# A change to a kernel

A Trainium2 kernel in Tile. Each change is traced through the code before it is run; then its result is given, and at the end why.

## The inputs

From the reference program:

~~~python
D_MODEL = 1024
BATCH = 1
SEQ = 1024
DEPTH = 1
DEC_BATCH = 8
DEC_SEQ = 1
PAST_LEN = 4096
PAGE_SIZE = 128
MIX_WIDTH = D_MODEL
MLA_HEADS = 8
MLA_HEAD_DIM = 64
ROPE_DIM = 32
KV_LORA = D_MODEL // 4
ATTN_WIDTH = MLA_HEADS * MLA_HEAD_DIM
CONV_CH = MIX_WIDTH - ATTN_WIDTH
CONV_K = 31
CONV_STATE = CONV_K - 1
MEM_TOKENS = 256
MEM_HEADS = 4
MEM_HEAD_DIM = D_MODEL // MEM_HEADS
D_FF = 4 * D_MODEL
Q_BLOCK = 128
ROPE_BASE = 10000.0
LN_EPS = 1e-5
ALPHA = (2.0 * DEPTH) ** 0.25
BETA = (8.0 * DEPTH) ** -0.25
Q_COLS = MLA_HEADS * (MLA_HEAD_DIM + ROPE_DIM)
IN_COLS = Q_COLS + KV_LORA + ROPE_DIM + 2 * CONV_CH
MLA_SCALE = (MLA_HEAD_DIM + ROPE_DIM) ** -0.5
MEM_SCALE = MEM_HEAD_DIM ** -0.5
kernel_name = 'hymba_mla_conformer_deepnorm_decoder_step'
_first_inputs = setup_inputs
_narrow_inputs = setup_inputs
~~~

The reference program's inputs, by name, type and shape:

~~~text
x_prompt: float32 [1, 1024, 1024]
x_sample: float32 [8, 1, 1024]
cache_ckv: float32 [1, 320, 128, 256]
cache_krope: float32 [1, 320, 128, 32]
state_conv: float32 [1, 8, 30, 512]
cache_mem_k: float32 [1, 8, 256, 4, 256]
cache_mem_v: float32 [1, 8, 256, 4, 256]
page_table: int32 [8, 32]
mem_prompt: float32 [1, 256, 1024]
w_in: float32 [1, 1024, 2080]
kv_norm_g: float32 [1, 256]
w_uk: float32 [1, 256, 8, 64]
w_uv: float32 [1, 256, 8, 64]
conv_w: float32 [1, 31, 512]
conv_b: float32 [1, 512]
conv_ln_g: float32 [1, 512]
conv_ln_b: float32 [1, 512]
w_o: float32 [1, 1024, 1024]
ln1_g: float32 [1, 1024]
ln1_b: float32 [1, 1024]
w_xq: float32 [1, 1024, 1024]
w_xk: float32 [1, 1024, 1024]
w_xv: float32 [1, 1024, 1024]
w_xo: float32 [1, 1024, 1024]
ln2_g: float32 [1, 1024]
ln2_b: float32 [1, 1024]
w_up: float32 [1, 1024, 4096]
w_down: float32 [1, 4096, 1024]
ln3_g: float32 [1, 1024]
ln3_b: float32 [1, 1024]
~~~

## The kernel

This version passes the check below. Parts that the changes do not touch are left out, as marked.

~~~python
from contextlib import ExitStack
import numpy as np
import concourse.bass as bass
import concourse.tile as tile
from concourse import bass_isa, mybir
from concourse._compat import with_exitstack
F32 = mybir.dt.float32
F32R = mybir.dt.float32r
BF16 = mybir.dt.bfloat16
I32 = mybir.dt.int32
AF = mybir.ActivationFunctionType
ALU = mybir.AluOpType
# ... lines 13 to 15 left out
P = 128
D = 1024
KD = D // P
S = 1024
NTL = S // P
DB = 8
NT = S + DB
CH = NT // 3
H = 8
HD = 64
RD = 32
QD = HD + RD
LAT = 256
CC = 512
NCT = CC // P
# ... lines 31 to 33 left out
MHD = 256
FF = 4096
NF = FF // P
# ... lines 37 to 51 left out
HT = NT // 2
TCH = ((0, 252), (252, HT))
NPAIR = NF // 2
KG = 2
NBLOCK = 2
# ... lines 57 to 96 left out
def decoder_step(ctx: ExitStack, tc: tile.TileContext, I: dict, O: dict):
    nc = tc.nc
    V, A, G, T = nc.vector, nc.scalar, nc.gpsimd, nc.tensor
    def pool(name, bufs=1, side="left", space=None):
# ... lines 101 to 105 left out
    class Banks:
# ... lines 107 to 109 left out
        def tile(self, shape, dtype, tag, name):
            b = self.of[tag].pop(0)
            self.of[tag].append(b)
            bank_order.remove(b)
            bank_order.append(b)
            return bank_pool.tile(shape, dtype, tag=f"bank{b}", bufs=1, name=name)
    def ff(ap):
        return ap.bitcast(F32)
    def cast(eng, dst, src):
        if eng == "a":
            return A.copy(dst, src)
        if eng == "v":
            return V.tensor_copy(dst, src)
        return G.tensor_scalar(dst, src, 1.0, 1.0, op0=ALU.mult, op1=ALU.mult)
    def lows(eng, dst, src, hi):
        return (V if eng == "v" else G).tensor_tensor(dst, src, ff(hi), op=ALU.subtract)
# ... lines 126 to 131 left out
    SP = 32
    def sample_rows(pool_, XH, XL):
        xs = pool_.tile([P, KD, SP + DB], F32R, name="xs")
        G.memset(ff(xs), 0.0)
        V.tensor_copy(xs[:, :, 0:DB], XH[:, :, S:NT])
        V.tensor_copy(xs[:, :, SP:], XL[:, :, S:NT])
        return xs
    def mm2(out, l, rh, rl, start, stop):
        T.matmul(out[:SP + DB], l, rh, start=start, stop=False)
        T.matmul(out[:SP + DB], l, rl, start=False, stop=stop)
    kp = ctx.enter_context(pool("const"))
    ident = kp.tile([P, P], F32, name="ident")
    nc.sync.dma_start(ident, I["k_ident"])
# ... lines 145 to 168 left out
    with ExitStack() as c1:
# ... lines 170 to 175 left out
        def to_T(src, rows, dh, dl, c0, he="a", le="v"):
# ... lines 177 to 189 left out
        utail, usn = mix[:CONV_S, 2, :CC], mix[SP:SP + DB, 2, :CC]
        wp = c1.enter_context(pool("w1", side="right"))
        WCOL = LAT + RD
        def load_w(cols, apart=False):
            parts, c = [], 0
            for a, n in cols:
                parts.append((c, a, n))
                c += n
            raws, hs_, ls_ = [], [], []
            for g in range(2):
                raws.append(wp.tile([P, 4, WCOL], F32, tag="raw", bufs=2, name="wraw"))
                hs_.append(wp.tile([P, 4, WCOL], F32R, tag="wh", bufs=4, name="wh"))
                ls_.append(wp.tile([P, 4, WCOL], F32R, tag="wl", bufs=4, name="wl"))
            for ps_ in [[p] for p in reversed(parts)] if apart else [parts]:
                for g in range(2):
                    for c, a, n in ps_:
                        nc.sync.dma_start(
                            raws[g][:, :, c:c + n],
                            I["w_in"][0, g * 512:(g + 1) * 512, a:a + n].rearrange("(k p) c -> p k c", p=P))
# ... lines 209 to 214 left out
        def load_x(tiles):
            for i in tiles:
                rows = P if i < NTL else DB
                xin = p0.tile([P, D], F32, tag="xin", bufs=4, name="xin")
                src = I["x_prompt"][0, i * P:(i + 1) * P, :] if i < NTL else I["x_sample"].rearrange("b t d -> (b t) d")
                nc.sync.dma_start(xin[:rows], src)
                to_T(xin, rows, XH, XL, i * P)
        def small_loads():
            for n, nm in enumerate(("conv_b", "conv_ln_g", "conv_ln_b")):
                nc.sync.dma_start(cvec[:, n, :], I[nm].rearrange("o (c p) -> p (o c)", p=P))
            nc.sync.dma_start(rope.rearrange("p a b c -> p (a b c)"), I["k_rope"])
            nc.sync.dma_start(kvg, I["kv_norm_g"].rearrange("o c -> (o c)").partition_broadcast(P))
            poff = p0.tile([P, 5], F32, name="poff")
            nc.sync.dma_start(poff, I["k_poff"])
            pexp = p0.tile([NPG, P], F32, name="pexp")
            nc.sync.dma_start(pexp, I["k_pexp"])
            pti = p0.tile([NPG, DB], I32, name="pti")
            nc.sync.dma_start(pti, I["page_table"].rearrange("b g -> g b"))
# ... lines 233 to 239 left out
            nc.sync.dma_start(cwn, I["conv_w"].rearrange("o k c -> (o k) c"))
# ... lines 241 to 244 left out
            stn = I["state_conv"].rearrange("o b k c -> (o b k) c")
# ... lines 246 to 262 left out
        for ct in range(NCT):
            wh, wl = w_next if ct == 0 else glu_w(ct)
            u = up.tile([P, CK - 1 + NT], F32, tag="u", bufs=4, name="u")
            us_.append(u)
            V.memset(u[:, 0:CK - 1], 0.0)
            for c in range(3):
# ... lines 269 to 273 left out
                for dst, w0 in ((pb, P), (pa, 0)):
                    for k in range(KD):
                        mm3(dst, wh(k, slice(w0, w0 + P)), wl(k, slice(w0, w0 + P)), XH[:, k, cols], XL[:, k, cols],
                            k == 0, k == KD - 1)
                sg = wp.tile([P, CH], F32, tag="tmp", bufs=2, name="sg")
# ... lines 279 to 291 left out
        nc.sync.dma_start(O["new_conv_s"][0, :, 0:CK - 2, :], I["state_conv"][0, :, 1:CK - 1, :])
# ... lines 293 to 306 left out
        xs = sample_rows(wp, XH, XL)
        wh, wl = load_w([(C0, LAT + RD)])
        for i in range(NTL + 1):
            rows, c0 = (P, i * P) if i < NTL else (DB, S)
            dst = cn[:, i, :] if i < NTL else cs
# ... lines 312 to 318 left out
            if i == NTL:
                ts = wp.tile([P, WCOL], F32, tag="tmp", bufs=2, name="ts")
                A.copy(ts[:DB], t[SP:SP + DB])
                V.tensor_tensor(ts[:DB], t[:DB], ts[:DB], op=ALU.add)
                t = ts
            sq = wp.tile([P, LAT], F32, tag="tmp", bufs=2, name="sq")
            ss = wp.tile([P, 1], F32, tag="ss", bufs=2, name="ss")
            A.activation(sq[:rows], t[:rows, 0:LAT], AF.Square, accum_out=ss[:rows])
            r = rstd_of(wp, ss[:rows], rows, 1.0 / LAT, "rs")
            A.copy(dst[:rows, LAT:], t[:rows, LAT:])
            V.scalar_tensor_tensor(dst[:rows, 0:LAT], t[:rows, 0:LAT], r[:rows], kvg[:rows], op0=ALU.mult, op1=ALU.mult)
            tmp = wp.tile([P, 1, RD], F32, tag="rt", bufs=2, name="rt")
            rotate(G, dst[:rows, None, LAT:], 1, tmp[:rows], rows, i)
            if i < NTL:
                nc.sync.dma_start(O["new_ckv_p"][0, 0, c0:c0 + P, :], dst[:, 0:LAT])
                nc.sync.dma_start(O["new_krope_p"][0, 0, c0:c0 + P, :], dst[:, LAT:])
            else:
                nc.sync.dma_start(O["new_ckv_s"][0, :, 0, :], dst[:, 0:LAT])
                nc.sync.dma_start(O["new_krope_s"][0, :, 0, :], dst[:, LAT:])
        for un in range(3):
            wh, wl = load_w([(un * 256, 256)])
            for i in range(NTL + 1):
                rows, c0 = (P, i * P) if i < NTL else (DB, S)
                dst = qn[:, i, :] if i < NTL else qs
# ... lines 343 to 350 left out
                A.copy(dst[:rows, cols], t[:rows] if i < NTL else t[SP:SP + DB])
                if i == NTL:
                    V.tensor_tensor(dst[:, cols], t[:DB], dst[:, cols], op=ALU.add)
                if un == 2:
                    tmp = wp.tile([P, H, RD], F32, tag="tmp", bufs=2, name="rtq")
                    rotate(V, dst[:rows].rearrange("p (h c) -> p h c", c=QD)[:, :, HD:], H, tmp[:rows], rows, i)
        for ct, u in enumerate(us_):
            cut = (512, 512, 256, 256)[ct]
            if cut:
                acc = mixC[:, ct, 0:cut]
                G.tensor_scalar(acc, u[:, 0:cut], convw[:, ct, 0:1], cvec[:, 0, ct:ct + 1], op0=ALU.mult, op1=ALU.add)
                for j in range(1, CK):
                    w = wp.tile([P, S // 2], F32, tag="tap", bufs=2, name="tap")
# ... lines 364 to 374 left out
        rows, c0 = (P, i * P) if i < NTL else (DB, S)
# ... lines 376 to 394 left out
    with ExitStack() as c3:
# ... lines 396 to 398 left out
        nc.sync.dma_start(mf, I["k_mask"])
        def lat_weights(nm):
            raw = ap_.tile([P, 2, H * HD], F32, tag="pr", bufs=5, name=nm + "raw")
            nc.sync.dma_start(raw, I[nm].rearrange("o (k p) h d -> p (o k) (h d)", p=P))
            wh = ap_.tile([P, 2, H * HD], F32R, name=nm + "h")
            wl = ap_.tile([P, 2, H * HD], F32R, name=nm + "l")
            split(wh, wl, raw, "p", "v")
# ... lines 406 to 430 left out
        def values(h4):
            v = ap_.tile([P, NTL, 4, 2, HD], F32R, tag="vhl", bufs=1, name="vhl")
            hc = slice(h4 * 4 * HD, (h4 + 1) * 4 * HD)
            for i in range(NTL):
                t = ps.tile([P, 4, HD], F32, tag="pv", name="tv")
                tf = t.rearrange("p a b -> p (a b)")
                for k in range(2):
                    ic = slice(i * P, (i + 1) * P)
                    mm3(tf, LH[:, k, ic], LL[:, k, ic], uvh[:, k, hc], uvl[:, k, hc], k == 0, k == 1)
                split(v[:, i, :, 0, :], v[:, i, :, 1, :], t)
            vhl[h4] = v
        def keys(h):
            for g in range(2):
                t = ps.tile([P, 512], F32, tag="pv", name="tk")
                cols = slice(g * 512, (g + 1) * 512)
                hc = slice(h * HD, (h + 2) * HD)
                for k in range(2):
                    mm3(t, ukh[:, k, hc], ukl[:, k, hc], LH[:, k, cols], LL[:, k, cols], k == 0, k == 1)
# ... lines 449 to 464 left out
        def scores(h, i):
# ... lines 466 to 473 left out
            for b in range(nbk):
# ... lines 475 to 482 left out
                scs.append((sc, n))
# ... lines 484 to 495 left out
        def weights(h, i):
# ... lines 497 to 520 left out
            if i % 4 == 3:
                o = os_.pop((h, g))
                dst = mixA[(h % 2) * HD:(h % 2 + 1) * HD, h // 2, g * 512:(g + 1) * 512]
                mla_end.append(A.copy(dst, o[HD:]))
                V.tensor_tensor(dst, o[:HD], dst, op=ALU.add)
# ... lines 526 to 554 left out
    with ExitStack() as c2:
# ... lines 556 to 562 left out
        ckv = I["cache_ckv"].rearrange("o n (s t) l -> (o n s) (t l)", t=8)
        krc = I["cache_krope"].rearrange("o n (s t) r -> (o n s) (t r)", t=32)
# ... lines 565 to 568 left out
        def gather_part(b, c):
            raw = (dp if b % 2 else ra).tile([P, 8, LAT], F32, tag="raw", bufs=4 + (b % 2 == 0), name="craw")
            G.indirect_dma_start(raw.rearrange("p t l -> p (t l)"), None, ckv,
                                 bass.IndirectOffsetOnAxis(ap=idx[:, b, c:c + 1], axis=0))
            raws.setdefault(b, []).append(raw)
# ... lines 574 to 577 left out
        nc.sync.dma_start(uk, I["w_uk"].rearrange("o (k p) h d -> p (o k) (h d)", p=P))
# ... lines 579 to 607 left out
        nc.sync.dma_start(summ, I["k_summ"])
# ... lines 609 to 723 left out
                on = dp.tile([P, 2, H], F32, tag="on", bufs=2, name="on")
# ... lines 725 to 730 left out
        def memory_in():
            for m in range(2):
                for g in range(2):
                    xin = pm.tile([P, 512], F32, tag="kwl", bufs=3, name="min")
                    nc.sync.dma_start(xin, I["mem_prompt"][0, m * P:(m + 1) * P, g * 512:(g + 1) * 512])
# ... lines 736 to 739 left out
        def memory_kv(h, wname, oname):
            acc = ps.tile([P, 2, MHD], F32, tag="mk", name="mk")
            for q in range(4):
                raw = pm.tile([P, 2, MHD], F32, tag="kwl", bufs=3, name="kraw")
                wh = pm.tile([P, 2, MHD], F32R, tag="kwh", bufs=2, name="kwh")
                nc.sync.dma_start(raw, I[wname][0, q * 256:(q + 1) * 256, h * MHD:(h + 1) * MHD]
                                  .rearrange("(k p) c -> p k c", p=P))
                wl = pm.tile([P, 2, MHD], F32R, tag="kwl", bufs=3, name="kwl")
                split(wh, wl, raw, "p", "v")
# ... lines 749 to 771 left out
        with tc.manual_schedule(engines={mybir.EngineType.PE}):
            for n in range(len(halves) + 3):
# ... lines 774 to 783 left out
                if n >= 3:
                    v = values(*halves[n - 3])
                    if next(v, ends) is not ends:
                        ends.append(v)
                if 1 <= n <= len(halves) and halves[n - 1][1]:
                    soft.append(softmax(halves[n - 1][0]))
# ... lines 790 to 800 left out
    spill = ctx.enter_context(tc.tile_pool(name="spill", bufs=1, space=DRAM))
    X1 = spill.tile([NT, D], F32, name="X1")
    X2 = spill.tile([NT, D], F32, name="X2")
# ... lines 804 to 809 left out
    def load_square(wp, nm, hp=None, **slot):
        out, last = [], {}
        whs = hp.tile([P, KD, D], F32R, name=f"{nm}h", **slot) if hp else None
        for k in range(KD):
            raw = wp.tile([P, D], F32, tag=f"l{k + 1}", name=f"{nm}r{k}")
            nc.sync.dma_start(raw, I[nm][0, k * P:(k + 1) * P, :])
            wh = whs[:, k] if hp else wp.tile([P, D], F32R, name=f"{nm}h{k}")
            wl = wp.tile([P, D], F32R, tag=f"l{k}", name=f"{nm}l{k}")
            last.update(split(wh, wl, raw, "pa"[k % 2], "v"))
            out.append((wh, wl))
# ... lines 820 to 825 left out
    def load_gb(pl, n):
        gb = pl.tile([P, 2, D], F32, name=f"gb{n}")
        for j, s in enumerate("gb"):
            nc.sync.dma_start(gb[:, j, :], I[f"ln{n}_{s}"].rearrange("o c -> (o c)").partition_broadcast(P))
        return gb
    def normalise(dst, src, mv, r, gb, rows, cols=slice(0, D)):
        V.scalar_tensor_tensor(dst, src, mv[:rows, 0:1], gb[:rows, 0, cols], op0=ALU.subtract, op1=ALU.mult)
        V.scalar_tensor_tensor(dst, dst, r[:rows], gb[:rows, 1, cols], op0=ALU.mult, op1=ALU.add)
# ... lines 834 to 846 left out
    def project_norm(ps, pl, wts, last, residual, gb, keep, order, npre, first, mid):
        def product(tiles):
# ... lines 849 to 853 left out
            for i in tiles:
                x = pl.tile([P, D], F32, tag="x", bufs=3, name="x")
                nc.sync.dma_start(x[:tile_cols(i)[0]], residual(i))
                rs.append(x)
                acc.append([ps.tile([P, 512], F32, tag="mm", name="po") for _ in range(2)])
# ... lines 859 to 868 left out
            for i, x, ts in zip(tiles, rs, acc):
                rows, _ = tile_cols(i)
                for n, t in enumerate(ts):
                    cols = slice(n * 512, (n + 1) * 512)
                    V.scalar_tensor_tensor(x[:rows, cols], x[:rows, cols], ALPHA, t[:rows], op0=ALU.mult, op1=ALU.add)
                    if i == NTL:
                        V.tensor_tensor(x[:rows, cols], x[:rows, cols], t[SP:SP + DB], op=ALU.add)
# ... lines 876 to 891 left out
    def x_in(i):
        return I["x_prompt"][0, i * P:(i + 1) * P, :] if i < NTL else I["x_sample"].rearrange("b t d -> (b t) d")
    with ExitStack() as c4:
        ps = Banks(mm=6, tr=2)
        wp = c4.enter_context(pool("wo", side="left"))
# ... lines 897 to 899 left out
        def sample_mix():
            uv = pl.tile([P, 2, H * HD], F32, tag="x", bufs=3, name="uvn")
            nc.sync.dma_start(uv, I["w_uv"].rearrange("o (k p) h d -> p (o k) (h d)", p=P))
# ... lines 903 to 914 left out
        with tc.issue_after(tail["pa"].ins), tc.issue_after(tail["pv"].ins):
            for i in range(3):
                split_mix(i)
            wts, last = load_square(wp, "w_o")
# ... lines 919 to 924 left out
        def load_xq(h):
            xp = xqs[h % 2]
            wh, wl = xp.tile([P, KD, 256], F32R, tag="wh", name="xwh"), []
            for g in range(2):
                ks = slice(NCT * g, NCT * g + NCT)
                raw = (xqs[1] if h else wp).tile([P, NCT, 256], F32, tag="raw" if h else "l8", name="xwr")
                nc.sync.dma_start(raw, I["w_xq"][0, g * 512:(g + 1) * 512, h * 256:(h + 1) * 256]
                                  .rearrange("(k p) c -> p k c", p=P))
                wl.append(xp.tile([P, NCT, 256], F32R, tag=f"l{g}", name="xwl"))
                split(wh[:, ks], wl[g], raw, "p", "v")
            return wh, wl
        xws = []
        project_norm(ps, pl, wts, last, x_in, gb, X1, ORD4, 3, None, lambda: (sample_mix(), xws.append(load_xq(0))))
# ... lines 938 to 967 left out
    with ExitStack() as c5:
        ps = Banks(mm=4, sq=1, qb=2, tr=1)
        ks = c5.enter_context(pool("ks", side="right"))
        xqs.append(c5.enter_context(pool("wxq2", side="right")))
        q2ab = mp.tile([P, 4, 2, NT], F32R, tag="m", name="q2ab")
        def sample_scores(h):
# ... lines 974 to 978 left out
            for g in range(4):
                kt = ks.tile([P, 2, 2, MHD], F32, tag="kt", bufs=3, name="kt")
                for j in range(2):
                    nc.sync.dma_start(kt[:, j], I["cache_mem_k"][0, 2 * g + j, :, h, :].rearrange("(m p) d -> p m d", p=P))
# ... lines 983 to 992 left out
        for h in range(MH):
            qh, qlo = (q2ab[:, 2 * h + j] if h < 2 else qx.tile([P, 2, NT], F32R, name=f"q2{j}{h}") for j in range(2))
            Q2.append((qh, qlo))
# ... lines 996 to 1013 left out
    with ExitStack() as c6:
# ... lines 1015 to 1043 left out
        def sample_values(b):
            if b == 0:
                acc.extend(ps.tile([64, 512], F32, tag="oa", name="oa") for _ in range(2))
            for m in range(2):
                w = pz[:, b, m].rearrange("p a h b -> p (a h b)")
                for n in range(2):
                    vr = pl.tile([P, 512], F32, tag="vsr", bufs=3, name="vsr")
                    nc.sync.dma_start(vr, I["cache_mem_v"][0, b, m * P:(m + 1) * P, 2 * n:2 * n + 2].rearrange("p h d -> p (h d)"))
                    vh = pl.tile([P, 512], F32R, tag="vsh", bufs=3, name="vsh")
                    vl = pl.tile([P, 512], F32R, tag="vsl", bufs=3, name="vsl")
                    split(vh, vl, vr, "p", "v")
                    T.matmul(acc[n], w, vh, start=(b == 0 and m == 0), stop=False)
                    T.matmul(acc[n], w, vl, start=False, stop=(b == DB - 1 and m == 1))
        for h in range(MH):
            kh, kl, vh, vl = kv
            qh, qlo = Q2[h]
            for g in range(2):
                pth = pl.tile([P, 2, 512], F32R, tag="pxh", bufs=2, name="pxh")
                ptl = pl.tile([P, 2, 512], F32R, tag="pxl", bufs=2, name="pxl")
                for ii in range(2):
                    sc = ps.tile([P, 2, MT], F32, tag="sc", name="scx")
                    for j in range(2):
                        i = 4 * g + 2 * ii + j
                        for e in range(2):
                            ic = slice(i * P, (i + 1) * P)
                            mm3(sc[:, j, :], qh[:, e, ic], qlo[:, e, ic], kh[:, e, :], kl[:, e, :], e == 0, e == 1)
                    nm = pl.tile([P, 2], F32, tag="nm", bufs=4, name="nmx")
                    V.reduce_max(nm, sc, axis=AX.X, negate=True)
                    pr = pl.tile([P, 2, MT], F32, tag="prx", bufs=3, name="prx")
                    sm = pl.tile([P, 2], F32, tag="smx", bufs=4, name="smx")
                    for j in range(2):
                        A.activation(pr[:, j, :], sc[:, j, :], AF.Exp, bias=nm[:, j:j + 1], scale=1.0, accum_out=sm[:, j:j + 1])
                    V.reciprocal(sm, sm)
                    for j in range(2):
                        G.tensor_scalar(pr[:, j, :], pr[:, j, :], sm[:, j:j + 1], 1.0, op0=ALU.mult, op1=ALU.mult)
                    t = ps.tile([P, 2, 2, P], F32, tag="tr", name="tpx")
                    for m in range(2):
                        for j in range(2):
                            T.transpose(t[:, m, j, :], pr[:, j, m * P:(m + 1) * P], ident)
                    tv = t.rearrange("p m j c -> p m (j c)")
                    cols = slice(ii * 256, (ii + 1) * 256)
                    split(pth[:, :, cols], ptl[:, :, cols], tv)
                for e in range(2):
                    o = ps.tile([P, 512], F32, tag="ov", name="ov")
                    for m in range(2):
                        ec = slice(e * P, (e + 1) * P)
                        mm3(o, vh[:, m, ec], vl[:, m, ec], pth[:, m, :], ptl[:, m, :], m == 0, m == 1)
                    split(XH[:, 2 * h + e, g * 512:(g + 1) * 512], XL[:, 2 * h + e, g * 512:(g + 1) * 512], o)
                if g == 0 and h + 1 < MH:
                    kv = load_kv(h + 1)
                if 2 * h + g == 1:
                    sample_softmax()
                elif 2 * h + g > 1:
                    sample_values(vb.pop(0))
        for b in vb:
            sample_values(b)
        oba = kp.tile([64, 768], F32, tag="qs", name="oba")
        obb = kp.tile([64, 256], F32, tag="cs", name="obb")
        A.copy(oba[:, 0:512], acc[0])
        A.copy(oba[:, 512:], acc[1][:, 0:256])
        A.copy(obb, acc[1][:, 256:])
        hxp.__exit__(None, None, None)
        sxp.__exit__(None, None, None)
        qxp.__exit__(None, None, None)
    with ExitStack() as c7:
        ps = Banks(mm=6, tr=2)
        wp = c7.enter_context(pool("wxo", side="left"))
        ufp = pool("wu", side="right")
        uf = ufp.__enter__()
        uwp = pool("wus", side="right")
        us2 = uwp.__enter__()
        pl = c7.enter_context(pool("p7", side="right"))
        wts, last = load_square(wp, "w_xo", mp, tag="m")
        gb = load_gb(pl, 2)
        def x1_of(i):
            rows, c0 = tile_cols(i)
            return X1[c0:c0 + rows, :]
        def sample_out():
            t = ps.tile([P, KD, 64], F32, tag="tr", name="tos")
            for k in range(KD):
                src = oba[:, k * P:(k + 1) * P] if k < 6 else obb[:, (k - 6) * P:(k - 5) * P]
                T.transpose(t[:, k, :], src, ident[:64, :64])
            os_ = pl.tile([P, KD, DB], F32, name="os")
            ol_ = pl.tile([P, KD, DB], F32, name="ol")
            for h in range(MH):
                ks = slice(2 * h, 2 * h + 2)
                A.copy(ol_[:, ks, :], t[:, ks, 32 + h * DB:32 + (h + 1) * DB])
                V.tensor_tensor(os_[:, ks, :], t[:, ks, h * DB:(h + 1) * DB], ol_[:, ks, :], op=ALU.add)
            split(XH[:, :, S:NT], XL[:, :, S:NT], os_, "v", "v")
        uraw, usum, uw = {}, {}, {}
# ... lines 1134 to 1150 stand in the diff
                    t = uf.tile([P, 4, P], F32, tag=f"s{n}", name=f"us{n}")
                    G.tensor_tensor(t, x, y, op=op)
                    usum[p, n] = t
                if q == 6:
                    summed(1, a21, a22, ALU.add)
                    summed(2, usum[p, 1], a11, ALU.subtract)
                elif q == 7:
                    summed(3, a11, a21, ALU.subtract)
                elif q == 3:
                    summed(4, a12, usum[p, 2], ALU.subtract)
                src = {1: a11, 2: a12, 4: a22, 11: a11, 12: a12, 21: a21, 22: a22}.get(q)
                if src is None:
                    src = usum[p, {3: 4, 5: 1, 6: 2, 7: 3}[q]]
                w = us2.tile([P, 2, 4, P], F32R, tag="w", bufs=4, name="uhl")
                split(w[:, 0], w[:, 1], src)
                uw[p, q] = w[:, 0], w[:, 1]
                yield
        upw = up_weights()
        project_norm(ps, pl, wts, last, x1_of, gb, X2, ORD7, 3, sample_out, lambda: [next(upw) for _ in range(4)])
    hc = {(q, g): spill.tile([P, KG, HT], F32, name=f"hc{q}{g}") for q in range(1, 8) for g in range(NPAIR // KG)}
    p8p = pool("p8")
    wp = p8p.__enter__()
    T1H, T1L = (wp.tile([P, 4, HT], F32R, name=n) for n in ("T1H", "T1L"))
    p8tp = pool("p8t")
    wt = p8tp.__enter__()
    for q in (6, 5, 1):
        for _ in range(2):
            wt.tile([P, HT], F32, tag=f"s{q}", bufs=2, name=f"s{q}")
    p8ep = pool("p8e", side="right")
    we = p8ep.__enter__()
    TT = mp.tile([P, 4, 4, HT], F32R, tag="m", name="TT")
    T2H, T2L, T3H, T3L = (TT[:, n] for n in range(4))
    up_, lo_ = slice(0, 4), slice(4, 8)
    def differences(a, b):
        w, q = b - a, slice(a - HT, b - HT)
        def whole(n, ks, cols):
            t = we.tile([P, 4, TCH[0][1]], F32, tag=f"d{n}", name=f"d{n}")[:, :, :w]
            if cols is not None:
                V.tensor_tensor(t, ff(XH[:, ks, cols]), ff(XL[:, ks, cols]), op=ALU.add)
            return t
        x11, x12, x22 = whole(0, up_, q), whole(1, up_, slice(a, b)), whole(2, lo_, slice(a, b))
        V.tensor_tensor(x11, x12, x11, op=ALU.subtract)
        t2 = whole(3, None, None)
        V.tensor_tensor(t2, x22, x11, op=ALU.subtract)
        split(T2H[:, :, q], T2L[:, :, q], t2)
        split(T1H[:, :, q], T1L[:, :, q], x11)
        V.tensor_tensor(x12, x22, x12, op=ALU.subtract)
        split(T3H[:, :, q], T3L[:, :, q], x12)
    def last_difference(a, b):
        w, q = b - a, slice(a - HT, b - HT)
        t = we.tile([P, 4, TCH[0][1]], F32, tag="d2", name="d2")[:, :, :w]
        V.tensor_tensor(t, ff(XH[:, lo_, q]), ff(XL[:, lo_, q]), op=ALU.add)
        V.tensor_tensor(t, t, ff(T2H[:, :, q]), op=ALU.subtract)
        V.tensor_tensor(t, t, ff(T2L[:, :, q]), op=ALU.subtract)
        split(XH[:, up_, a:b], XL[:, up_, a:b], t)
    first, second = slice(0, HT), slice(HT, NT)
    moving = {1: (XH[:, up_, first], XL[:, up_, first]), 2: (XH[:, lo_, first], XL[:, lo_, first]),
              3: (XH[:, lo_, second], XL[:, lo_, second]), 4: (XH[:, up_, second], XL[:, up_, second]),
              5: (T1H, T1L), 6: (T2H, T2L), 7: (T3H, T3L)}
    ps = Banks(a=4, b=2, c=2)
    acc, part, hh = {}, {}, {}
    def each(ts):
        return [(t[:, 0:b - a], slice(a, b)) for t, (a, b) in zip(ts, TCH)]
    def square(p, n, ts, other=None):
        x = wp.tile([P, HT], F32, tag="x", bufs=2, name="hx")
        h = wp.tile([P, HT], F32, tag=f"h{n}", name=f"h{n}")
        if other is None:
            for t, c in each(ts):
                A.activation(x[:, c], t, AF.Relu)
            V.tensor_tensor(h, x, x, op=ALU.mult)
        else:
            for t, c in each(ts):
                V.tensor_tensor(x[:, c], t, other[:, c], op=ALU.add)
            V.scalar_tensor_tensor(h, x, 0.0, x, op0=ALU.max, op1=ALU.mult)
# ... lines 1225 to 1231 stand in the diff
            out(m, t)
        if n == 11:
            out(2, hh[p, 11])
        elif n == 22:
            out(5, hh[p, 22])
            summed(1, 11, 22, ALU.add)
        elif n == 12:
            summed(3, 12, 22, ALU.subtract)
            summed(6, 11, 12, ALU.add)
        elif n == 21:
            summed(4, 21, 11, ALU.subtract)
            summed(7, 21, 22, ALU.add)
    def up(p, q):
        wh, wl = uw.pop((p, q))
        mh, ml = moving[q]
        bank = "abcacaa"[q - 1]
        if q in (1, 2, 5):
            acc[p, bank] = [ps.tile([P, 512], F32, tag=bank, name=f"u{bank}") for _ in TCH]
        ts = acc[p, bank]
        for t, (a, b) in zip(ts, TCH):
            for k in range(4):
                mm3(t[:, 0:b - a], wh[:, k, :], wl[:, k, :], mh[:, k, a:b], ml[:, k, a:b],
                    k == 0 and q in (1, 2, 5), k == 3, q in (6, 7, 3, 4))
        if q in (1, 5, 6):
            s_ = wt.tile([P, HT], F32, tag=f"s{q}", bufs=2, name=f"s{q}")
            for t, c in each(ts):
                A.copy(s_[:, c], t)
            part[p, q] = s_
        else:
            n = {2: 11, 7: 22, 3: 12, 4: 21}[q]
            square(p, n, ts, None if q == 4 else part.pop((p, {2: 1, 7: 5, 3: 6}[q])))
            outputs(p, n)
    def up_blocks(p):
        for j in range(2):
            for i in range(2):
                ts = [ps.tile([P, 512], F32, tag="bc"[i] if j else "a", name="ub") for _ in TCH]
                for t, (a, b) in zip(ts, TCH):
                    cols = slice(j * HT + a, j * HT + b)
                    for k in range(KD):
                        wh, wl = uw[p, 10 * (i + 1) + k // 4 + 1]
                        mm3(t[:, 0:b - a], wh[:, k % 4, :], wl[:, k % 4, :], XH[:, k, cols], XL[:, k, cols],
                            k == 0, k == KD - 1)
                square(p, 10 * (i + 1) + j + 1, ts)
                if j and p + 1 < NBLOCK:
# ... lines 1276 to 1282 stand in the diff
            if p == 0:
                for c0 in parts:
                    differences(*c0)
        for _ in range(3):
            next(upw)
# ... lines 1288 to 1293 stand in the diff
    p8tp.__exit__(None, None, None)
    p8p.__exit__(None, None, None)
    xtbp.__exit__(None, None, None)
    YT = mp.tile([P, KD, NT], F32, tag="m", name="YT")
    NGR = NPAIR // KG
    with ExitStack() as c9:
        sp2 = c9.enter_context(pool("st2", side="right"))
        a6p = c9.enter_context(pool("a6"))
        a6 = {}
        for nm in ("ah1", "al1", "bh1", "bl1", "br1", "br0", "bh0", "bl0", "ah0", "al0"):
            sp2.tile([P, KG, HT], F32 if nm[1] == "r" else F32R, tag=nm, name=nm[:2])
        turn = {}
# ... lines 1306 to 1313 stand in the diff
                              .rearrange("(k p) c -> p k c", p=P))
# ... lines 1315 to 1328 stand in the diff
            return hi, lo
        def squares(q, g, cols):
            w = cols[1] - cols[0]
            r = in_turn("br")[:, :, :w]
            nc.sync.dma_start(r, hc[q, g][:, :, cols[0]:cols[1]])
            hi, lo = in_turn("bh")[:, :, :w], in_turn("bl")[:, :, :w]
            split(hi, lo, r)
            return hi, lo
        GOES = {3: ((0, 1, 1), (1, 1, 1)), 5: ((0, 1, 1), (0, 0, -1)), 1: ((0, 0, 1), (1, 1, 1)), 2: ((1, 0, 1), (1, 1, -1)),
                4: ((0, 0, 1), (1, 0, 1)), 7: ((0, 0, 1),), 6: ((1, 1, 1),)}
        begun = set()
        def evict(q, m, t, a, b):
            src = t
            if len(GOES[q]) == 2 and a and q != 3:
                src = a6p.tile([P, HT // 2 + 6], F32, tag="ev", bufs=4, name="ev")[:, :b - a]
                A.copy(src, t)
            for i, j, sign in GOES[q]:
                y = YT[:, 4 * i + m, j * HT + a:j * HT + b]
                if (i, j, m, a) not in begun:
                    begun.add((i, j, m, a))
                    if q == 3 and i == 0:
                        V.tensor_copy(y, src)
                    else:
                        A.mul(y, src, float(sign))
                else:
                    V.tensor_tensor(y, y, src, op=ALU.add if sign > 0 else ALU.subtract)
        y2 = None
        def norm_of(i):
            rows, c0 = tile_cols(i)
            y = us2.tile([P, 2, 512], F32, tag="w", bufs=4, name="y")
            xr = y2.tile([P, 2, 512], F32, tag="xr", bufs=3, name="xr")
            nc.sync.dma_start(xr[:rows], X2[c0:c0 + rows, :].rearrange("r (g c) -> r g c", c=512))
            st = y2.tile([P, 8], F32, tag="st", bufs=3, name="nst")
            for g in range(2):
                t = ps.tile([P, 512], F32, tag="tr", name="ty")
                for k in range(4):
                    T.transpose(t[:rows, k * P:(k + 1) * P], YT[:, 4 * g + k, c0:c0 + rows], ident)
                V.scalar_tensor_tensor(y[:rows, g], xr[:rows, g], ALPHA, t[:rows], op0=ALU.mult, op1=ALU.add,
                                       accum_out=st[:rows, g:g + 1])
                if g == 0:
                    yield
            nm, r = st[:rows, 4:5], st[:rows, 5:6]
            V.tensor_tensor(nm, st[:rows, 0:1], st[:rows, 1:2], op=ALU.add)
            V.tensor_scalar(nm, nm, -1.0 / D, 0.0, op0=ALU.mult, op1=ALU.add)
            for g in range(2):
                A.activation(xr[:rows, g], y[:rows, g], AF.Square, bias=nm, scale=1.0, accum_out=st[:rows, 2 + g:3 + g])
            V.tensor_tensor(r, st[:rows, 2:3], st[:rows, 3:4], op=ALU.add)
            V.tensor_scalar(r, r, 1.0 / D, EPS, op0=ALU.mult, op1=ALU.add)
            G.tensor_tensor(r, r, mhalf[:rows], op=ALU.pow)
            dst = O["y_p"][0, c0:c0 + rows, :] if i < NTL else O["y_s"].rearrange("b t d -> (b t) d")
            for g in range(2):
                cols = slice(g * 512, (g + 1) * 512)
                V.scalar_tensor_tensor(xr[:rows, g], y[:rows, g], nm, gb3[:rows, 0, cols], op0=ALU.add, op1=ALU.mult)
# ... lines 1382 to 1388 stand in the diff
                    for t, a, b in ts[m]:
                        mc = slice(m * P, (m + 1) * P)
                        mm3(t[:, 0:b - a], ws[0][:, k, mc], ws[1][:, k, mc], bs[0][:, k, a:b], bs[1][:, k, a:b],
                            first_ and k == 0, last_ and k == KG - 1)
                yield m
        steps = [(q, g, None) for q in DNQ[:-1] for g in range(NGR)] + [(DNQ[-1], g, c) for c in (1, 0) for g in range(NGR)]
        ready = {}
        def prepare(n):
            if n < len(steps):
                q, g, c = steps[n]
                early = {3: g // 2 - 1 if g % 2 == 0 and g else None, 4: 3 + g if g < 5 else None}.get(q)
                ready[n] = a6.get(g) if q == 6 else weights(q, g), squares(q, g, (0, HT) if c is None else TCH[c])
                if early is not None:
# ... lines 1402 to 1415 stand in the diff
                           for a, b in (TCH if c is None else TCH[c:c + 1])] for m in range(4)]
                ws, bs = ready.pop(n)
                for m in product(ws, bs, [[x[:3] for x in r] for r in ts], g == 0, g == NGR - 1):
                    if g == NGR - 1:
                        for t, a, b, o in ts[m]:
                            evict(q, m, t[:, 0:b - a], o, o + b - a)
                if c is not None:
                    at = (1 - c) * NGR + g
                    while todo and todo[0][0] <= at:
                        for _ in todo.pop(0)[1]:
                            pass
                    if at == 2 * NGR - 2:
                        ends = [norm_of(4), norm_of(5)]
                        for x in ends:
                            next(x)
            for x in ends:
                next(x, None)
    uwp.__exit__(None, None, None)
    ufp.__exit__(None, None, None)
CONV_S = CK - 1
_INS = ["x_prompt", "x_sample", "cache_ckv", "cache_krope", "state_conv", "cache_mem_k", "cache_mem_v", "page_table",
        "mem_prompt", "w_in", "kv_norm_g", "w_uk", "w_uv", "conv_w", "conv_b", "conv_ln_g", "conv_ln_b", "w_o",
        "ln1_g", "ln1_b", "w_xq", "w_xk", "w_xv", "w_xo", "ln2_g", "ln2_b", "w_up", "w_down", "ln3_g", "ln3_b"]
_OUTS = [("y_p", (1, S, D)), ("y_s", (DB, 1, D)), ("new_ckv_p", (1, 1, S, LAT)), ("new_krope_p", (1, 1, S, RD)),
         ("new_conv_p", (1, 1, CK - 1, CC)), ("new_mem_k", (1, 1, MT, MH, MHD)), ("new_mem_v", (1, 1, MT, MH, MHD)),
         ("new_ckv_s", (1, DB, 1, LAT)), ("new_krope_s", (1, DB, 1, RD)), ("new_conv_s", (1, DB, CK - 1, CC))]
def kernel(**inputs):
    import concourse.bacc as bacc
    from concourse.bass_utils import run_bass_kernel_spmd
    nc = bacc.Bacc("TRN2", target_bir_lowering=False, num_devices=1)
    arrays, ins, outs = {}, {}, {}
    feed = {n: np.ascontiguousarray(inputs[n]) for n in _INS}
    feed.update(host_constants())
    for n, a in feed.items():
        arrays["in_" + n] = a
        ins[n] = nc.dram_tensor("in_" + n, a.shape, mybir.dt.from_np(a.dtype), kind="ExternalInput").ap()
    for n, shape in _OUTS:
        outs[n] = nc.dram_tensor("out_" + n, shape, F32, kind="ExternalOutput").ap()
    with tile.TileContext(nc, schedule_with_timeline_sim=True) as tc:
        decoder_step(tc, ins, outs)
    r = run_bass_kernel_spmd(nc, [arrays], core_ids=[0])
    return tuple(r.results[0]["out_" + n] for n, _ in _OUTS)
~~~

## The check

Each version is built for the chip and then run in the instruction-level simulator with its race detector on. The run must end, and the outputs must be finite and agree with the reference within bounds. A version can fail by a data race, a semaphore race, a deadlock, NaN or inf, wrong values, a read of memory that it has not written, or a refusal by the build. The simulator fills memory that was never written with NaN and refuses most reads of bytes that still belong to an earlier tile. Tile gives a tile its slot at its first write; tiles of one tag take their slots in the order in which the code first writes them, while other ready work may be reordered; a deadlock over slots is found when the kernel is built. The race detector takes semaphore waits and drains, with what follows from them, as order. Queue order serves between TensorE's matmuls and transposes, except in the row-tile case below; on another engine it does not order a compute instruction's write after an earlier compute instruction's read, whatever the distance. It also counts as data races, when nothing orders them, two engines on one PSUM bank and 32-partition quadrant, reads included; two matmuls from different row tiles of one tiling mode into one bank and quadrant; and two Pool instructions in which different Q7 cores both read or both write the same 16 partitions, the cores being counted from each operand's start partition. A wait on an engine's compute instruction covers its earlier compute instructions. Most reads of SBUF or PSUM bytes last written under another tensor's name are refused, padding included.

## Change 1, to the kernel above

~~~diff
--- before.py
+++ after.py
@@ -1134,17 +1134,19 @@
         n0 = NBLOCK
         usteps = [(n0, 1), (n0, 2), (n0 + 1, 1), (n0 + 1, 2)] + [(p, q) for p in (n0, n0 + 1) for q in UPQ[2:]] + \
             [(p, q) for p in range(n0 + 2, NPAIR) for q in UPQ]
-        def raw_tile(name):
-            return uf.tile([P, 2 * HT], F32, tag="raw", bufs=4, name=name)[:, :D]
+        def raw_tile(name, e):
+            return uf.tile([P, D], F32, tag=f"raw{e}", bufs=2, name=name)
+        def up_raw(p):
+            uraw[p] = []
+            for e in range(2):
+                r = raw_tile("uraw", e).rearrange("p (k c) -> p k c", c=P)
+                f = (p + e * NPAIR) * P
+                nc.sync.dma_start(r, I["w_up"][0, :, f:f + P].rearrange("(k p) c -> p k c", p=P))
+                uraw[p].append(r)
         def up_weights():
             for p, q in [(p, q) for p in range(NBLOCK) for q in (11, 12, 21, 22)] + usteps:
                 if p not in uraw:
-                    uraw[p] = []
-                    for e in range(2):
-                        r = raw_tile("uraw").rearrange("p (k c) -> p k c", c=P)
-                        f = (p + e * NPAIR) * P
-                        nc.sync.dma_start(r, I["w_up"][0, :, f:f + P].rearrange("(k p) c -> p k c", p=P))
-                        uraw[p].append(r)
+                    up_raw(p)
                 r1, r2 = uraw[p]
                 a11, a12, a21, a22 = r1[:, 0:4], r1[:, 4:8], r2[:, 0:4], r2[:, 4:8]
                 def summed(n, x, y, op):
@@ -1225,7 +1227,7 @@
         hh[p, n] = h
     def outputs(p, n):
         def out(m, h):
-            nc.sync.dma_start(hc[m, p // KG][:, p % KG, :], h)
+            (nc.gpsimd if p == NPAIR - 1 else nc.sync).dma_start(hc[m, p // KG][:, p % KG, :], h)
         def summed(m, x, y, op):
             t = wp.tile([P, HT], F32, tag="hs", bufs=3, name="hs")
             V.tensor_tensor(t, hh[p, x], hh[p, y], op=op)
@@ -1276,7 +1278,7 @@
                     next(upw), next(upw)
         for n in (11, 22, 12, 21):
             outputs(p, n)
-    with tc.manual_schedule(engines={mybir.EngineType.PE}):
+    with tc.manual_schedule(engines={mybir.EngineType.PE, mybir.EngineType.SP}):
         parts = ((HT, 6 * P), (6 * P, 7 * P), (7 * P, NT))
         for p in range(NBLOCK):
             up_blocks(p)
@@ -1288,6 +1290,8 @@
         for c0 in parts:
             last_difference(*c0)
         for p, q in usteps:
+            if q == 1 and NBLOCK + 1 < p + 1 < NPAIR:
+                up_raw(p + 1)
             next(upw, None)
             up(p, q)
     p8ep.__exit__(None, None, None)
@@ -1306,8 +1310,8 @@
         def in_turn(nm):
             turn[nm] = turn.get(nm, 1) ^ 1
             return sp2.tile([P, KG, HT], F32 if nm == "br" else F32R, tag=f"{nm}{turn[nm]}", name=nm)
-        def raw_block(i, j, g, other=False):
-            t = us2.tile([P, KG * 512], F32, tag="w", bufs=4, name="ar6") if other else raw_tile("ar")
+        def raw_block(i, j, g, other=0):
+            t = us2.tile([P, KG * 512], F32, tag="w", bufs=4, name="ar6") if other == 2 else raw_tile("ar", other)
             t = t.rearrange("p (k c) -> p k c", c=512)
             r0 = j * (FF // 2) + g * KG * P
             nc.sync.dma_start(t, I["w_down"][0, r0:r0 + KG * P, i * 512:(i + 1) * 512]
@@ -1315,14 +1319,14 @@
             return t
         def weights(q, g):
             if q == 6:
-                x, y = raw_block(1, 0, g, True), raw_block(0, 0, g, True)
+                x, y = raw_block(1, 0, g, 2), raw_block(0, 0, g, 2)
                 G.tensor_tensor(x, x, y, op=ALU.subtract)
                 hi, lo = (a6p.tile([P, KG, 512], F32R, name=f"a6{s_}{g}") for s_ in "hl")
             else:
                 i, j = {3: (0, 0), 5: (0, 1), 1: (1, 1), 2: (1, 0), 4: (1, 1), 7: (0, 1)}[q]
                 x = raw_block(i, j, g)
                 if q in (5, 1, 2, 7):
-                    y = raw_block(*((0, 0) if q in (5, 1) else (1, 1)), g)
+                    y = raw_block(*((0, 0) if q in (5, 1) else (1, 1)), g, 1)
                     V.tensor_tensor(x, x, y, op=ALU.subtract if q == 7 else ALU.add)
                 hi, lo = in_turn("ah")[:, :, :512], in_turn("al")[:, :, :512]
             split(hi, lo, x)
@@ -1382,7 +1386,7 @@
             for g in range(2):
                 cols = slice(g * 512, (g + 1) * 512)
                 V.scalar_tensor_tensor(y[:rows, g], xr[:rows, g], r, gb3[:rows, 1, cols], op0=ALU.mult, op1=ALU.add)
-                nc.sync.dma_start(dst[:, cols], y[:rows, g])
+                (nc.gpsimd if i not in (4, 5) else nc.sync).dma_start(dst[:, cols], y[:rows, g])
         def product(ws, bs, ts, first_, last_):
             for m in range(4):
                 for k in range(KG):
@@ -1402,14 +1406,14 @@
                     a6[early] = weights(6, early)
         ps = Banks(acc=8)
         prepare(0)
-        with tc.manual_schedule(engines={mybir.EngineType.PE}):
+        with tc.manual_schedule(engines={mybir.EngineType.PE, mybir.EngineType.SP}):
             for n, (q, g, c) in enumerate(steps):
                 if (q, g, c) == (2, 0, None):
                     y2 = c9.enter_context(pool("y2"))
                     gb3 = load_gb(y2, 3)
                 if (q, g, c) == (DNQ[-1], 0, 1):
                     ps = Banks(acc=4, tr=4)
-                    todo = [(2 * i + 1, norm_of(i)) for i in range(4)] + [(8 + 2 * i + 1, norm_of(6 + i)) for i in range(3)]
+                    todo = [(2 * i + 1, norm_of(i)) for i in range(4)] + [(n, norm_of(i)) for n, i in ((8, 6), (10, 7), (11, 8))]
                 prepare(n + 1)
                 if g == 0:
                     ts = [[(ps.tile([P, 512], F32, tag="acc", name="pd"), *((a, b) if c is None else (0, b - a)), a)
~~~

### Trace

1. The diff, in order.
 - `raw_tile(name, e)`: tag `raw` with 4 slots of `[P, 2*HT]` becomes tags `raw0`/`raw1`, 2 slots each of `[P, D]`.
 - `up_raw(p)` takes the `w_up` loads out of the generator.
 - `outputs.out`: stores of pair 15 (`NPAIR - 1`) go on `nc.gpsimd`, the others stay on `nc.sync`.
 - The up phase: `manual_schedule` now lists PE and SP.
 - `usteps` loop: `up_raw(p + 1)` at `q == 1` for p from 3 to 14.
 - `raw_block`/`weights`: `other` becomes 0, 1 or 2, choosing `raw0`, `raw1` or `us2`'s `w`.
 - `norm_of`: the `y` stores move to `nc.gpsimd` except for tiles 4 and 5.
 - The down phase: SP listed too; `todo` becomes (8,6), (10,7), (11,8) for the later three.

2. Raw tiles. HT = 1032/2 = 516, so the old slot was 1032 fp32 = 4128 bytes, four of them 16512. The new ones are 4 x 4096 = 16384. Space falls. `rearrange("p (k c) -> p k c", c=P)` on 1024 columns gives 8 x 128; with c=512 in `raw_block`, KG*512 = 1024 gives 2 x 512. Shapes agree. All bytes of a load are written before they are read.

3. `up_raw` and the generator. `usteps` begins (2,1), (2,2), (3,1), (3,2), then the remaining q of 2, those of 3, then pairs 4 to 15. At (3,1), `up_raw(4)` runs; at (14,1), `up_raw(15)`. The generator's `if p not in uraw` then skips the load. If it had already reached the pair, it would be loaded twice: the `mid` lambda and `up_blocks(0)` take four steps each, for pairs 0 and 1, and the loop before `usteps` takes three, so the lead is a few steps. At (3,1) it is still within pairs 2 and 3, and at (p,1) within pair p. No double load appears.

4. Can `up_raw(4)` block SP for ever? Its `raw0` tile is the third after pairs 2 and 3, so it waits until pair 2's raw tile is released. The last reader is the weight split of pair 2's later q. Those splits need `us2` `w` slots (4), freed by PE in its order `up(2,1)`, `up(2,2)`, `up(3,1)`, `up(3,2)`, `up(2,6)` and so on. `up(3,2)` needs bank group b, freed when `square(2, 11)` has read it. That square writes `h11`, free once pair 1's outputs are stored, and those stores stand earlier on SP. `up(2,6)` needs only an `A.copy` out of bank a. Nothing here needs a later SP instruction, so this wait ends.

5. What does the code order of SP now say about the stores? Step (2,2) calls `square(2, 11)` and `outputs(2, 11)`: store of `hh[2,11]`. Step (3,1) gives `up_raw(4)`. Step (3,2) calls `square(3, 11)` and `outputs(3, 11)`: `out(2, hh[p, 11])`, store of `hh[3,11]`. Only afterwards come the remaining q of pair 2, with the stores of its other outputs. So the store of `hh[3,11]` precedes every store of hh[2,22], hh[2,12], hh[2,21] combinations on SP.

6. When can `hh[3,11]` be written? `h = wp.tile([P, HT], F32, tag=f"h{n}", name=f"h{n}")` gives no bufs, and `wp` is `pool("p8")`, whose default is `bufs=1`. There is thus one `h11` slot, held by `hh[2,11]` until its last reader. Besides its own store at (2,2), its readers are `summed(1, 11, 22)`, `summed(6, 11, 12)` and `summed(4, 21, 11)` of pair 2, all after (3,2) in code. With VectorE free to be reordered, the write of `hh[3,11]` simply slides behind them, and with SP free its store slid likewise. That is how the earlier kernel ends.

7. Do those readers need SP? Each `summed` takes `tag="hs", bufs=3` and stores its tile through `out`, on `nc.sync` since p = 2 is not 15. The order of q past 1 and 2 is in left-out lines, but dependencies fix enough: outputs 12 and 21 both read `hh[p,22]`, so 22 comes first.
 - Order 22, 12, 21: hs tiles are m=1; m=3, m=6; m=4, m=7. The last reader of h11 is m=4, the fourth tile.
 - Order 22, 21, 12: m=1; m=4, m=7; m=3, m=6. The last reader is m=6, the fifth tile.
 Either way it needs an hs slot past the third, so the store of one of pair 2's first three hs tiles must finish first.

8. Following the cycle: the stores of pair 2's first three hs tiles stand on SP behind the store of `hh[3,11]`; that store waits for the write of `hh[3,11]`; that write waits for the single `h11` slot; the slot waits for pair 2's fourth or fifth `summed`; that waits for an hs slot, which one of those three stores must free. Pair 1's hs tiles are stored earlier and leave at most three slots free. Could a slot come from elsewhere? No other tile uses tag `hs`, and pair 3's sums come later still. If `manual_schedule` holds SP to code order, as its use for PE suggests, nothing breaks the cycle.

9. PE in this state: `square(3, 11)` holds bank group b and one `x` slot of two. Pair 2's squares turn over the other `x` slot, so PE advances until `square` for later outputs stalls. There is no second path by which h11 is freed.

10. Other places. Pair 15's stores on the Pool queue and the `norm_of` stores are SBUF to DRAM fp32 without cast, legal there; Tile draws the waits to later `hc` reads. In `weights`, except for q 6, x takes `raw0` and y, where there is one, `raw1`, each released after the subtract, add or split, so two slots suffice. For `todo`, tile 8 spans columns 1024 to 1031 and lies in the second half like 6 and 7. `at` runs 0 to 15, so 8, 10 and 11 fall in the second c pass. In `todo`'s comprehension, `n` is local and does not disturb the loop's `n`.

11. Weighing: the down-phase edits show no fault. The up-phase cycle depends on code order alone, at the first interleaved pairs 2 and 3, with one `h11` slot and three `hs` slots. It would be met when the build assigns slots. The remaining doubt is how strictly SP is held to code order. The forecast is a deadlock.

Verdict before the run: it deadlocks (chance of passing: 14 in 100).

### Result

The version deadlocked.

~~~text
DeadlockException: Deadlock detected!
Tile h11_12609 (needed by I-12612, InstTensorScalarPtr from kernel.py::1226) is waiting for a slot of tag 'h11' (without tag= or offset=, a tile's tag is its name) of pool 'p8' (bufs=1); all of that tag's slots are held by h11_12536.
Tile hs_12790 (needed by I-12791, InstTensorTensor from kernel.py::1233) is waiting for a slot of tag 'hs' (without tag= or offset=, a tile's tag is its name) of pool 'p8' (bufs=3); all of that tag's slots are held by hs_12715, hs_12750, hs_12753.
Tile h22_12888 (needed by I-12891, InstTensorScalarPtr from kernel.py::1226) is waiting for a slot of tag 'h22' (without tag= or offset=, a tile's tag is its name) of pool 'p8' (bufs=1); all of that tag's slots are held by h22_12710.
Tile hx_12923 (needed by I-12925, InstTensorTensor from kernel.py::1225) is waiting for a slot of tag 'x' of pool 'p8' (bufs=2); all of that tag's slots are held by hx_12608, hx_12887.
Tile uc_13084 (needed by I-13086, InstMatmult from kernel.py::129) is waiting for a slot of tag 'bank3' of pool 'banks' (bufs=1); all of that tag's slots are held by uc_12831.
If the tiles on a line above must be live at the same time, raise bufs= for their tag or give some of them another tag.
  line 1458, in kernel: with tile.TileContext(nc, schedule_with_timeline_sim=True) as tc:
~~~

## Trying a fix

Step 8 found it. `h11_12609` is pair 3's tile behind `h11_12536`; `hs_12790` is pair 2's fourth sum, behind `hs_12715`, `hs_12750` and `hs_12753`. The SP line sets it off; only the `hh[3, 11]` store must leave SP's order, since later pairs finish one by one.

~~~diff
--- before.py
+++ after.py
@@ -1228,5 +1228,5 @@
     def outputs(p, n):
         def out(m, h):
-            (nc.gpsimd if p == NPAIR - 1 else nc.sync).dma_start(hc[m, p // KG][:, p % KG, :], h)
+            (nc.gpsimd if p == NPAIR - 1 or (p, m) == (NBLOCK + 1, 2) else nc.sync).dma_start(hc[m, p // KG][:, p % KG, :], h)
         def summed(m, x, y, op):
             t = wp.tile([P, HT], F32, tag="hs", bufs=3, name="hs")
~~~

Pair 2's sums can now be stored without waiting for `hh[3, 11]`, so `hs` turns over and `h11` is released. The moved store writes its own part of `hc[2, 1]`, and Pool is not under `manual_schedule`. No slot count or space changes. The later `up_raw` loads and the down phase appear to wait only on earlier work. A second cycle over SP's order, resting on left-out lines, remains the main risk; a pass is likely. Chance of passing: 83 in 100.

The patched version passed the check.

The pass confirms that taking this one store out of SP's order breaks the cycle; the patched version was not run on a chip. It cures the fault and gives up only SP's issue of that store, which goes on the Pool queue; `square(3, 11)` still waits for pair 2.

"only the `hh[3, 11]` store must leave SP's order" is too strong: by the code, five `hs` slots would also let pair 2's sums be written (not run).

## Why change 1 failed

The message shows the two slot waits, and the code and the patched run give the link between them: with SP held to code order, a store that waits for its tile also holds back the later stores on SP, and one of those had to free a slot that the release of the tile's own slot needed.

The first kernel had the same `h11` and `hs` slots and the same code order of these stores, but SP was not in its `manual_schedule`, so its stores could be reordered.

On a chip. The build stops while the instructions are being ordered, so no program exists and nothing reaches a chip.

The trace in hindsight. Steps 5 to 8 decided it.

Step 9 is false in part: "`square(3, 11)` holds bank group b". The adds copy the banks into `x` first; `I-12612` at `V.scalar_tensor_tensor` is what waits for `h11`, and `hx_12608` already holds its slot, so b is likely already released. Of the two that the step names, the `x` slot is the one still held.

Step 8 rested on a guess that SP keeps code order; the deadlock, and the pass once one store left SP, bear it out. Step 7 allowed for the unprinted `UPQ` order, and the cycle closes in both of its branches.

Step 4's claim that the wait of `up_raw(4)` ends fits a message naming no raw tile, and the patched version keeps that load and passes. Its reason is partly false: the last reader of pair 2's `raw0` tile is not a weight split. After q 2, `a11` and `a12` are read by the `summed` calls of q 6, 7 and 3; the one later split of raw data, `a22` at q 4, reads `raw1`.

To carry over. When a DMA queue is added to a manual schedule, list its DMAs, loads too, in code order and check that none waits, for its data or for a slot, on something that only a later DMA on that queue lets happen, above all where two iterations interleave over a single-slot tag.
